# A change to a kernel

A Trainium2 kernel in raw Bass. Each change is traced through the code before it is run; then its result is given, and at the end why.

## The inputs

From the reference program:

~~~python
D_MODEL = 1024
BATCH = 1
SEQ = 256
DEPTH = 2
GRID_W = 64
CTX_LEN = 256
N_MIXERS = 4
Q_BLOCK = 128
ROPE_BASE = 10000.0
EPS = 1e-6
ADA_CHUNKS = 6
RET_HEADS = 4
RET_DK = D_MODEL // RET_HEADS
RET_DV = 2 * RET_DK
RET_CHUNK = 128
DIFF_HEADS = 8
DIFF_DH = D_MODEL // (2 * DIFF_HEADS)
DIFF_DV = 2 * DIFF_DH
NA_HEADS = 16
NA_DH = D_MODEL // NA_HEADS
NA_WIN_H = 8
NA_WIN_W = 16
MLA_HEADS = 16
MLA_Q_RANK = 256
MLA_KV_RANK = 128
MLA_NOPE = 64
MLA_ROPE = 32
MLA_V = 64
MLA_QK = MLA_NOPE + MLA_ROPE
FFN_HIDDEN = -(-8 * D_MODEL // (3 * 256)) * 256
HEAD_DIM = 64
ROT_DIM = HEAD_DIM // 4
ROPE_THETA = 500000.0
A_Q_HEADS = 8
A_KV_HEADS = 2
A_WINDOW = 128
B_GROUPS = ((128, 1), (512, 4), (2048, 16))
N_B_GROUPS = 3
B_HEADS_PER_GROUP = 4
D_FF = 4 * D_MODEL
PLE_DIM = 256
N_BRANCHES = 2
LN_EPS = 1e-5
DEEPNORM_ALPHA = (2 * DEPTH) ** 0.25
DEEPNORM_BETA = (8 * DEPTH) ** -0.25
A_Q_W = A_Q_HEADS * HEAD_DIM
A_KV_W = A_KV_HEADS * HEAD_DIM
B_W = B_HEADS * HEAD_DIM
def setup_inputs(seed=0):
    out = dict(first_inputs(seed))
    for name, value in second_inputs(seed + 1).items():
        if name != "x":
            out[name + "_2"] = value
    return out
def setup_inputs(seed=0):
    import zlib
    import numpy as np
    out = dict(_drawn_inputs(seed))
    spreads = {}
    factors = {'ret_norm_g': 8.0,
     'diff_q_norm_g': 8.0,
     'diff_k_norm_g': 8.0,
     'diff_lambda': 8.0,
     'diff_subln_g': 28.014,
     'b_gate_2': 8.0,
     'a_sink_2': 59.026,
     'w_branch_a_2': 3.319,
     'w_branch_b_2': 4.367,
     'b_ple_gate_2': 5.841}
    for name, (base, spread) in spreads.items():
        noise = np.random.default_rng([zlib.crc32(name.encode()), seed]).standard_normal(out[name].shape)
        drawn = base * np.exp(spread * noise) if base else spread * noise
        out[name] = __import__('jax').numpy.asarray(drawn.astype(out[name].dtype))
    for name, factor in factors.items():
        out[name] = (out[name] * factor).astype(out[name].dtype)
    return out
~~~

## The kernel

This version passes the check below. Parts that the changes do not touch are left out, as marked.

~~~python
import math
from contextlib import ExitStack
import concourse.bass as bass
from concourse import mybir
F32 = mybir.dt.float32
F32R = mybir.dt.float32r
ALU = mybir.AluOpType
ACT = mybir.ActivationFunctionType
AX = mybir.AxisListType
P = 128
D = 1024
KD = D // P
# ... lines 13 to 93 left out
    raw, fill, before, pair, pair_free, seen, held = [], [], [], [], [], {}, {}
# ... lines 95 to 114 left out
RAW_OF, RAW_FILL, RAW_BEFORE, PAIR_OF, PAIR_FREE = slots()
class Side:
    def __init__(self):
        self.split = self.loaded = 0
        self.seen = {}
    def count(self, name):
        return self.seen.get(name, 0)
    def next(self, name, n=1):
        self.seen[name] = self.count(name) + n
        return self.seen[name]
def sizes():
    out = [UNIT] * TOTAL_UNITS
    for name, m in NAMED:
        out[FIRST_AT[name]] = m
    return out
SIZES = sizes()
def build(nc, A, out):
    ctx = ExitStack()
    with ctx:
        at_byte = [16512]
        def sb(name, shape, dt=F32, word=None):
            o = at_byte[0] if word is None else word
            n = 4 * math.prod(shape[1:])
            if word is None:
                at_byte[0] += n
                assert at_byte[0] <= 229344
            return nc.alloc_sbuf_tensor_at(name, shape, dt, offset=o, align_bytes=4)
        ARENA = 9984 + UNIT
        arena_at = at_byte[0]
        arena = sb("arena", [P, ARENA])
        at_byte[0] -= 4 * UNIT
        raw = sb("raw", [P, RAW_SLOTS, UNIT])
        w_hi = sb("w_hi", [P, 2, UNIT], F32R)
        w_lo = sb("w_lo", [P, 2, UNIT], F32R)
        hT_at = at_byte[0]
        hT_hi = sb("hT_hi", [P, KD, 512], F32R)
        hT_lo = sb("hT_lo", [P, KD, 512], F32R)
        big_at = at_byte[0]
        big_hi = sb("big_hi", [P, 8192], F32R)
# ... lines 154 to 159 stand in the diff
        w3_lo = sb("w3_lo", [P, UNIT], F32R, big_at + 4 * (8192 + 6144))
        KDUP = sb("KDUP", [P, 2, 256], F32, big_at + 4 * 5632)
        RT = sb("RT", [P, 2, 256], F32, big_at + 4 * (8192 + 5632))
        SPLIT_HI = [w_hi[:, 0, :], w_hi[:, 1, :], w2_hi[:, :], w3_hi[:, :]]
        SPLIT_LO = [w_lo[:, 0, :], w_lo[:, 1, :], w2_lo[:, :], w3_lo[:, :]]
        const = sb("const", [P, C_HELD])
        cols = sb("cols", [P, 161])
        mod = sb("mod", [P, 2, 48, 2])
        ones = sb("ones", [P, P])
        dec = sb("dec", [P, 5, 8])
        lam = sb("lam", [P, 4])
        st = sb("st", [P, 176])
        ps = ctx.enter_context(nc.psum_tensor("ps", [P, 8, 512], F32))
        names = ["unit_used", "hi_ready", "lo_ready", "out_stored", "const_in", "vec_in", "x_in", "x2_in", "dec_in",
                 "lam_in", "const2_in", "mask_a", "mask_b", "sink_in", "p_in", "ln1_in", "ln2_in", "bple_in",
                 "ones_set", "silu_c", "dec_abs", "dec_exp", "dec_ready", "lam_arg", "lam_exp", "x_ready",
                 "sq_ready", "rv_ready", "rs_ready", "xn_ready", "roped", "mask_arg", "mask_exp", "var_ready",
                 "rstd_ready", "on_hi", "on_lo", "ident_in", "sz_set", "cols_full", "cols_read",
                 "xt_full", "xt_read", "xm_ready", "h_part", "front_used", "xc_in", "ada_used", "row_ready", "at_full",
                 "mod_ready", "qk_read", "g_read", "qkt_full", "qkt_read", "sc_full", "sc_read", "v_read",
                 "rpv_full", "on_ready", "ot_full", "ot_mul", "rg_full", "rg_read", "xa_read", "x0_ready",
                 "tile_full", "gm_ready", "diag_ready", "silu_ready", "hid_hi", "hid_lo", "f_full", "f_read0",
                 "f_read1", "f_sq", "sq_read", "n_var", "n_rt", "n_ready", "k_turned", "k_read", "d_scored",
                 "d_max", "d_exp", "d_mixed", "d_turned", "d_read", "o_full2", "o_read2", "o_sq2", "o_var2",
                 "o_rt2", "o_ready2", "ot_full2", "ot_hi2", "ot_lo2", "y_full", "x_tile", "x_full", "xh", "h_ready",
# ... lines 185 to 191 stand in the diff
        p_read = [sem["p_read0"], sem["p_read1"]]
        unit_in = {r: ctx.enter_context(nc.semaphore(f"unit_in{r}")) for r in range(1, RAW_SLOTS)}
        front_in = [ctx.enter_context(nc.semaphore(f"front_in{j}")) for j in range(8)]
        ada_in = [ctx.enter_context(nc.semaphore(f"ada_in{j}")) for j in range(2)]
        ident = const[:, C_IDENT:C_IDENT + P]
        dist = const[:, C_DIST:C_DIST + 384]
        def at(a, *dims):
            n = math.prod(dims)
            assert a + n <= ARENA
            v = arena[:, a:a + n]
            if len(dims) == 2:
                v = v.rearrange("p (a b) -> p a b", a=dims[0])
            if len(dims) == 3:
                v = v.rearrange("p (a b c) -> p a b c", a=dims[0], b=dims[1])
            return v
        def big(t, a, *dims):
            n = math.prod(dims)
            v = t[:, a:a + n]
            if len(dims) == 2:
                v = v.rearrange("p (a b) -> p a b", a=dims[0])
            if len(dims) == 3:
                v = v.rearrange("p (a b c) -> p a b c", a=dims[0], b=dims[1])
            return v
        X4, XN4 = at(0, 4, 1024), at(4096, 4, 1024)
        vec, vec2, lvec = at(8192, 128), at(8320, 128), at(8448, 256)
        XTL, XTC, XNB = at(9984, 8, 256), at(0, 8, 256), (4096, 6144, 5120, 7168)
        FRONT_IN = [sb(f"front{j}", [P, 4, 512], F32, big_at + 4 * UNIT * j)[:, :, :] for j in range(8)]
        EXTRA_IN = [FRONT_IN[3], FRONT_IN[7]]
        LATE_IN = [raw[:, 0, 512 * j:512 * (j + 1)].unsqueeze(1) for j in range(2)]
        ACC = raw[:, 0, :].rearrange("p (s m n) -> p s m n", s=2, m=2)
        def piece(c, j):
            if c < EARLY:
                return range(4 * j, 4 * j + 4), EXTRA_IN[j]
            return (j,), LATE_IN[j % 2]
        def rows_of(c):
            d, n = EXTRA[c]
            return (0,) if d and n >= 4 else (0, 1)
        def acc_of(c):
            return (ACC[:, c % 2], 2 * (c + 1)) if c < EARLY else (ACC[:, 1], 2 * EARLY + KD * (c + 1 - EARLY))
        SZ = const[:, C_SZ:C_SZ + 256].rearrange("p (k m) -> p k m", k=KD)
        def xm_word(m, c):
            return (4096 if c < 4 else 6144) + m * 1024 + (c % 4) * 256
        def xm(m, c):
            return at(xm_word(m, c), 256)
        def turned_at(b, c):
            return ps[:, b + c // 2, (c % 2) * 256:(c % 2) * 256 + 256]
        def head_banks(h):
            return (4, 0) if h % 2 == 0 else (0, 4)
        lprod = at(8704, 2, 64)
        GATE, DIAG, TMP = at(4096, 2, 1024), at(6144, 2048), at(6144, 4, 512)
        SILU = at(8192, 1024)
        QK, PT, QKT, ON = at(0, 4, 512), at(0, 6, 256), at(2048, 4, 512), at(2048, 4, 512)
        VN, GT, ROPE = at(4096, 4, 512), at(6144, 4, 512), at(9728, 256)
        G1, G2, T1, T2 = (at(8192 + 384 * n, 384) for n in range(4))
        DQT, DKT = at(4096, 4, 256), at(5120, 4, 512)
        KN, QN, RT2 = at(8192, 4, 512), at(10240, 2, 512), at(11264, 512)
        DV = [sb(f"DV{hf}", [P, 4, 512], F32, big_at + 4 * (8192 * hf + 2048))[:, :, :] for hf in range(2)]
        PTF = sb("PTF", [P, 2, 512], F32, big_at + 4 * 4096)[:, :, :]
        SQR = [sb(f"SQR{j}", [P, 512], F32, big_at + 4 * 512 * j)[:, :] for j in range(4)]
        GATE_A = sb("GATE_A", [P, 1024], F32, big_at + 4 * 5120)[:, :]
        DO = sb("DO", [P, 2, 512], F32, big_at + 4 * (8192 + 5120))[:, :, :]
        GATE_DIAG = at(3072, 1024)
        def dp(h):
            return at(8192 if h in (5, 7) else 2048, 4, 512)
        def turned_late(c):
            return ps[:, 4 + (c // 2 + 2) % 4, (c % 2) * 256:(c % 2) * 256 + 256]
        X2, QBT, KBT, GS = at(0, 2, 1024), at(2048, 6, 256), at(3584, 6, 256), at(5120, 16, 256)
        QAT, PA, KAT, NA, NB, SINK = at(6144, 4, 256), at(7168, 4, 512), at(9216, 2, 256), at(9728, 2, 512), at(10752, 2, 512), at(11776, 8)
        PB, MB = at(9216, 4, 512).rearrange("p (s q) n -> p s q n", q=2), at(11264, 768)
        MA = const[:, C2_GAIN + 128:C2_GAIN + 640]
        PIN = MA.rearrange("p (t n) -> p t n", t=2)
        QC, QS, KC, KS = (MA[:, n * P:(n + 1) * P] for n in range(4))
        LNG, LNB, BPLE = at(2048, 1024), at(3072, 1024), at(4096, 1024)
        HID, PGT, PLE = at(5120, 4, 512), at(7168, 2, 1024), at(9216, 2, 1024)
        V0, PT0, OT0, PIN0, HID0 = 0, 2048, 4096, 5632, 2048
# ... lines 267 to 272 stand in the diff
            return 11 * lay + r // 2 + 1
        block = ctx.enter_context(nc.Block())
        def kpn(w):
            return w.rearrange("(k p) n -> p k n", p=P)
        def token_rows(w):
            return w.rearrange("(p t) n -> p t n", t=2)
        def bcast(row, n):
            return row.to_broadcast([P, n])
        @block.sync
        def _(sp):
            s = Side()
            def load(view, n, part):
                u = s.loaded
                assert n == SIZES[u], (u, n, SIZES[u])
                r = RAW_OF[u]
                v = RAW_BEFORE[u]
                if v is not None:
                    sp.wait_ge(sem["lo_ready"], v + 1)
                for j in range(2):
                    sp.dma_start(view(raw[:, r, 0:n], j), part(j)).then_inc(unit_in[r], 16)
                s.loaded += 1
            def by_k(w, k0, nk, c0, n):
                b = [0, nk // 2, nk]
                load(lambda d, j: d.rearrange("p (k n) -> p k n", k=nk)[:, b[j]:b[j + 1], :], nk * n,
                     lambda j: kpn(w)[:, k0 + b[j]:k0 + b[j + 1], c0:c0 + n])
            def pair(w, c0, gap):
                load(lambda d, j: d.rearrange("p (k g n) -> p k g n", k=KD, g=2)[:, :, j, :], UNIT,
                     lambda j: kpn(w)[:, :, c0 + j * gap:c0 + j * gap + P])
            def part(w, k0, c0, gap):
                load(lambda d, j: d.rearrange("p (k g n) -> p k g n", k=4, g=2)[:, :, j, :], UNIT,
                     lambda j: kpn(w)[:, k0:k0 + 4, c0 + j * gap:c0 + j * gap + 256])
            sp.dma_start(const[:, 0:P], A["table"][:, 0:P]).then_inc(sem["ident_in"], 16)
            def modulation(j):
                for k0 in (0, 4):
                    f = 2 * j + k0 // 4
                    for k in (0, 2):
                        sp.dma_start(FRONT_IN[f][:, k:k + 2, :], kpn(A["ada_w"][0])[:, k0 + k:k0 + k + 2, FRONT[j] * 512:(FRONT[j] + 1) * 512]).then_inc(front_in[f], 16)
# ... lines 310 to 459 left out
        def _(act):
            s = Side()
            def split(n):
                while s.split < min(n, TOTAL_UNITS):
# ... lines 464 to 468 left out
                    act.activation(SPLIT_HI[PAIR_OF[u]][:, 0:m], raw[:, RAW_OF[u], 0:m], ACT.Copy).then_inc(sem["hi_ready"], 1)
# ... lines 470 to 481 left out
            def row(b, a, n):
                act.activation(at(a, 512), bank(b), ACT.Copy).then_inc(sem["row_ready"], 1)
# ... lines 484 to 507 left out
            def turned_x(t):
                act.wait_ge(sem["xt_full"], s.next("xt_full"))
                act.activation((XTC if t >= 2 else XTL)[:, :, (t % 2) * P:(t % 2 + 1) * P], bank((4, 6, 0, 2)[t], 2).rearrange("p (c n) -> p c n", c=KD), ACT.Copy).then_inc(sem["xt_read"], 1)
# ... lines 511 to 542 left out
            def on_hi(h):
# ... lines 544 to 546 left out
                act.activation(big_hi[:, h * 2048:(h + 1) * 2048], GT.rearrange("p a b -> p (a b)"), ACT.Copy).then_inc(sem["on_hi"], 1)
            for h in range(RH):
# ... lines 549 to 562 left out
                act.activation(QK[:, :, 0:256], ps[:, a:a + 4, 0:256], ACT.Copy)
                act.activation(QK[:, :, 256:512], ps[:, a:a + 4, 256:512], ACT.Copy, scale=RDK ** -0.5).then_inc(sem["qk_read"], 1)
# ... lines 565 to 570 left out
                act.activation(GT[:, 0:2, :], ps[:, a:a + 2, :], ACT.Silu).then_inc(sem["g_read"], 1)
                ahead(f"g0{h}")
                used(f"g1{h}")
                act.activation(GT[:, 2:4, :], ps[:, a + 2:a + 4, :], ACT.Silu).then_inc(sem["g_read"], 1)
                ahead(f"g1{h}")
                act.wait_ge(sem["qkt_full"], h + 1)
                act.activation(QKT[:, :, :], ps[:, b:b + 4, :], ACT.Copy).then_inc(sem["qkt_read"], 1)
                ahead(f"va{h}")
                used(f"vb{h}")
                act.activation(VN[:, :, :], ps[:, a:a + 4, :], ACT.Copy).then_inc(sem["v_read"], 1)
                ahead(f"vb{h}")
            def gate_rows(b, n):
                act.wait_ge(sem["rg_full"], s.next("rg_full"))
                act.activation(GATE.rearrange("p a b -> p (a b)"), bank(b, 4), ACT.Copy).then_inc(sem["rg_read"], 1)
# ... lines 585 to 624 left out
            def up(i):
# ... lines 626 to 633 left out
                act.activation(big_hi[:, c:c + 512], SILU[:, (i % 2) * 512:(i % 2 + 1) * 512], ACT.Copy).then_inc(sem["hid_hi"], 1)
# ... lines 635 to 663 left out
            def f_evict(n, dst):
# ... lines 665 to 670 left out
                act.activation(dst, bank(6 + n % 2), ACT.Copy).then_inc(f_read[n % 2], 1)
# ... lines 672 to 675 left out
            def q_turned(b):
                act.wait_ge(sem["k_turned"], s.next("k_turned"))
                act.activation(DQT.rearrange("p a b -> p (a b)"), bank(b, 2), ACT.Copy).then_inc(sem["k_read"], 1)
            def k_turned(b, t0):
                act.wait_ge(sem["k_turned"], s.next("k_turned"))
                act.activation(DKT[:, :, t0 * P:(t0 + 2) * P], bank(b, 2).rearrange("p (c n) -> p c n", c=4), ACT.Copy).then_inc(sem["k_read"], 1)
            def gate_row(dst, b):
                act.wait_ge(sem["rg_full"], s.next("rg_full"))
                act.activation(dst, bank(b, 2), ACT.Copy).then_inc(sem["rg_read"], 1)
# ... lines 685 to 691 left out
            def d_turned(h):
# ... lines 693 to 695 left out
                act.activation(PTF.rearrange("p a b -> p (a b)"), bank(4, 2), ACT.Copy).then_inc(sem["d_read"], 1)
# ... lines 697 to 769 left out
            o_norm(132, slice(0, 4))
# ... lines 771 to 785 left out
            o_norm(148, slice(0, 3))
# ... lines 787 to 789 left out
            o_norm(148, slice(3, 4))
# ... lines 791 to 820 left out
            def up1(i):
# ... lines 822 to 825 left out
                act.activation(v, bank(UP_BANK[i % 4])[:, 0:256], ACT.Silu).then_inc(sem["silu_ready"], 1)
# ... lines 827 to 829 left out
                act.activation(big_hi[:, a:a + 256], v, ACT.Copy).then_inc(sem["hid_hi"], 1)
            for i in range(2):
                used(f"f{i}")
                act.activation(SILU[:, i * 256:(i + 1) * 256].rearrange("p (t n) -> p t n", t=2),
                               bank(UP_BANK[i]).rearrange("p (t g n) -> p t g n", t=2, g=2)[:, :, 0, :], ACT.Silu).then_inc(sem["silu_ready"], 1)
                ahead4(f"f{i}")
            for i in range(2):
                act.wait_ge(sem["hid_turned"], i + 1)
                act.activation(big_hi[:, i * 256:(i + 1) * 256], bank(UP_BANK[i])[:, 0:256], ACT.Copy).then_inc(sem["hid_hi"], 1)
# ... lines 839 to 846 left out
            def layer(l):
# ... lines 848 to 856 left out
                def x_hi(t, b):
                    act.wait_ge(sem["x_full"], s.next("x_full"))
                    act.activation(h2_hi[:, :, t * P:(t + 1) * P], bank(b, 2).rearrange("p (c n) -> p c n", c=KD), ACT.Copy).then_inc(sem["xh"], 1)
                def half_done():
                    act.wait_ge(sem["in_half"], s.next("in_half"))
                def nat(dst, t, r):
                    act.activation(dst[:, t, :], bank(r % 2), ACT.Copy).then_inc(p_read[r % 2], 1)
                def nat_q(dst, b):
                    act.activation(dst[:, 1, :], bank(b), ACT.Copy).then_inc(sem["q_read"], 1)
                def turned(dst, b, n):
                    act.wait_ge(sem["t_full"], s.next("t_full"))
                    act.activation(dst.rearrange("p a b -> p (a b)"), bank(b, 2)[:, 0:n], ACT.Copy).then_inc(sem["t_read"], 1)
# ... lines 869 to 887 left out
                def pt_half(b, n, a):
                    act.wait_ge(sem["pt_full"], s.next("pt_full"))
                    act.activation(PT2[:, a:a + n * 512], bank(b, n), ACT.Copy).then_inc(sem["pt_act"], 1)
                def pt_half_b(h):
                    pt_half(6, 1, 1024 * h)
                def pv_hi_a(g):
                    act.wait_ge(sem["pv_full"], s.next("pv_full"))
                    act.activation(big_hi[:, OT0 + g * 512:OT0 + (g + 1) * 512], bank(2), ACT.Copy).then_inc(sem["pv_hi"], 1)
                def pv_hi_b(n):
                    act.wait_ge(sem["pv_full"], s.next("pv_full"))
                    a = OT0 + 1024 + n * 256
                    act.activation(big_hi[:, a:a + 256], bank(6)[:, 0:256], ACT.Copy).then_inc(sem["pv_hi"], 1)
                def v5(t):
                    act.activation(VB[:, t, 512:1024], bank((9 + t) % 2), ACT.Copy).then_inc(p_read[(9 + t) % 2], 1)
# ... lines 902 to 923 left out
                act.activation(KAT.rearrange("p a b -> p (a b)"), bank(4), ACT.Copy)
                act.activation(QBT[:, 0:2, :].rearrange("p a b -> p (a b)"), bank(5), ACT.Copy).then_inc(sem["t_read"], 1)
# ... lines 926 to 967 left out
                exponentials_b(0)
                exponentials_b(1)
                gate(5, 15)
                pv_hi_b(0)
                ahead("G5")
                gate(6, 16)
                pt_half_b(0)
                ahead("G6")
                pt_half_b(1)
                gate(7, 18)
                pv_hi_b(1)
                ahead("G7")
                ahead("BA0")
                act.wait_ge(sem["t_full"], s.next("t_full"))
                act.activation(big_hi[:, PIN0:PIN0 + 512], bank(4), ACT.Copy).then_inc(sem["ple_hi"], 1)
                ahead("BA1")
                act.wait_ge(sem["ple_full"], s.next("ple_full"))
                act.activation(PLE[:, 0, :], bank(2, 2), ACT.Copy, scale=0.5).then_inc(sem["ple_read"], 1)
                used("PL")
                act.activation(PLE[:, 1, :], bank(4, 2), ACT.Copy, scale=0.5).then_inc(sem["ple_read"], 1)
                ahead("PL")
                for i in range(4):
                    act.wait_ge(sem["mix_ready"], s.next("mix_ready"))
                    act.activation(big_hi[:, i * 512:(i + 1) * 512], GS[:, 2 * i:2 * i + 2, :].rearrange("p a b -> p (a b)"),
                                   ACT.Copy, scale=0.5).then_inc(sem["mix_hi"], 1)
                ahead("BB")
                rstd(0)
                split(base + AFTER["O"] + 2)
                x_hi(0, 6)
                split(base + AFTER["O"] + 4)
                rstd(1)
                x_hi(1, 0)
                act.wait_ge(sem["gl_ready"], s.next("gl_ready"))
                act.activation(PGT[:, 0, :], PGT[:, 0, :], ACT.Tanh, scale=0.5).then_inc(sem["gate_ready"], 1)
                ahead("PG")
                act.wait_ge(sem["gl_ready"], s.next("gl_ready"))
# ... lines 1004 to 1010 stand in the diff
                    act.activation(big_hi[:, a:a + 512], HID[:, n % 4, :], ACT.Copy).then_inc(sem["hid2_hi"], 1)
                up(0)
                up(1)
                for g in range(5):
                    up(2 * g + 2)
                    up(2 * g + 3)
                    ahead(f"D{g}")
                for n in range(12, 16):
                    up(n)
                ahead("D5")
                if l:
                    rstd(0)
                    rstd(1)
            for l in range(2):
                layer(l)
        @block.vector
        def _(dve):
            s = Side()
            drain = dve.drain
            op = dve.tensor_tensor
            ts = dve.tensor_scalar
            def flat(v):
                return v.rearrange("p a b -> p (a b)")
            def split(n):
                while s.split < min(n, TOTAL_UNITS):
                    u = s.split
                    m = SIZES[u]
                    dve.wait_ge(sem["hi_ready"], u + 1)
                    op(SPLIT_LO[PAIR_OF[u]][:, 0:m], raw[:, RAW_OF[u], 0:m],
                       SPLIT_HI[PAIR_OF[u]][:, 0:m].bitcast(F32), ALU.subtract).then_inc(sem["lo_ready"], 1)
                    s.split += 1
            def lo(dst, src, hi):
                return op(dst, src, hi.bitcast(F32), ALU.subtract)
            def used(name):
                dve.wait_ge(sem["unit_used"], FIRST_END[name])
            def ahead(name):
# ... lines 1047 to 1054 left out
            stt = dve.scalar_tensor_tensor
# ... lines 1056 to 1115 left out
            def mod_sums(b):
# ... lines 1117 to 1122 left out
                dve.tensor_reduce(m.rearrange("p j m -> p m j"), ps[:, b:b + r, :].rearrange("p m (j n) -> p m j n", j=4), AX.X, ALU.add)
                drain()
                op(m, m, bias, ALU.add).then_inc(sem["mod_ready"], 1)
            def weigh(n=1):
                for _ in range(n):
# ... lines 1128 to 1133 left out
                    for x, k in enumerate(ks):
                        if k:
                            drain()
                        for m in rows_of(c):
                            if k == 0:
                                i = ts(acc[:, m, :], rows[:, x, :], SZ[:, k, m:m + 1], None, ALU.mult)
                            else:
                                i = stt(out=acc[:, m, :], in0=rows[:, x, :], scalar=SZ[:, k, m:m + 1], in1=acc[:, m, :], op0=ALU.mult, op1=ALU.add)
# ... lines 1142 to 1192 left out
            for h in range(RH):
# ... lines 1194 to 1238 left out
                sc = ps[:, b:b + 3, :].rearrange("p b (h n) -> p (b h) n", h=2)
# ... lines 1240 to 1425 left out
            def d_max(h):
# ... lines 1427 to 1429 left out
                dve.tensor_reduce(st[:, 96 + a:100 + a], ps[:, 0:4, :], AX.X, ALU.max)
                drain()
                ts(st[:, 104 + a:108 + a], st[:, 96 + a:100 + a], -DDH ** -0.5, None, ALU.mult).then_inc(sem["d_max"], 1)
            def d_mix(h):
# ... lines 1434 to 1440 left out
                stt(out=st[:, b:b + 2], in0=sums[:, :, 0], scalar=lam[:, 0:1], in1=over[:, :, 1], op0=ALU.mult, op1=ALU.mult)
                drain()
                for q in range(2):
                    i = stt(out=dp(h)[:, 2 * q, :], in0=dp(h)[:, 2 * q + 1, :], scalar=st[:, b + q:b + q + 1], in1=dp(h)[:, 2 * q, :], op0=ALU.mult, op1=ALU.add)
# ... lines 1445 to 1462 left out
            def o_lo(b, a, n):
                dve.wait_ge(sem["ot_hi2"], s.next("ot_hi2"))
                stt(out=big_lo[:, a:a + n], in0=bank(b, 2)[:, 0:n], scalar=cols[:, V_SUB:V_SUB + 1], in1=big_hi[:, a:a + n].bitcast(F32),
# ... lines 1466 to 1518 left out
            o_var(132, slice(0, 4), 3)
            d_max(4)
            o_norm(132, slice(0, 4), 4)
# ... lines 1522 to 1534 left out
            o_var(148, slice(0, 3), 6)
            o_norm(148, slice(0, 3), 3)
# ... lines 1537 to 1539 left out
            o_var(148, slice(3, 4), 7)
            o_norm(148, slice(3, 4), 1)
# ... lines 1542 to 1560 left out
            def tile_split(t, c0):
                dve.wait_ge(sem["xm_ready"], s.next("xm_ready"))
                src = at(6144 + 1024 * t, 8, P)[:, c0:c0 + 2, :]
                hi, low = (v[:, c0:c0 + 2, t * P:(t + 1) * P] for v in (h2_hi, h2_lo))
# ... lines 1565 to 1589 left out
            for i in range(2):
                dve.wait_ge(sem["silu_ready"], 22 + i + 1)
                v = SILU[:, i * 256:(i + 1) * 256].rearrange("p (t n) -> p t n", t=2)
                op(v, v, bank(UP_BANK[i]).rearrange("p (t g n) -> p t g n", t=2, g=2)[:, :, 1, :], ALU.mult).then_inc(sem["gm_ready"], 1)
                ahead4(f"f{i}")
            for i in range(2):
                dve.wait_ge(sem["hid_hi"], 22 + i + 1)
                lo(big_lo[:, i * 256:(i + 1) * 256], bank(UP_BANK[i])[:, 0:256], big_hi[:, i * 256:(i + 1) * 256]).then_inc(sem["hid_lo"], 1)
            def up1(i):
                dve.wait_ge(sem["silu_ready"], 22 + i + 1)
                v = SILU[:, (i % 4) * 256:(i % 4 + 1) * 256]
                op(v, v, bank(UP_BANK[i % 4])[:, 256:512], ALU.mult).then_inc(sem["gm_ready"], 1)
# ... lines 1602 to 1643 left out
            def layer(l):
# ... lines 1645 to 1650 left out
                def x_lo(t, b):
                    dve.wait_ge(sem["xh"], s.next("xh"))
                    c = slice(t * P, (t + 1) * P)
                    lo(h2_lo[:, :, c], bank(b, 2).rearrange("p (c n) -> p c n", c=KD), h2_hi[:, :, c]).then_inc(sem["h_ready"], 1)
                def copied(r):
                    dve.wait_ge(p_read[r % 2], ring(l, r))
                def ln(t, gains, value):
# ... lines 1658 to 1669 left out
                    stt(out=X2[:, t, :], in0=X2[:, t, :], scalar=st[:, m:m + 1], in1=LNG, op0=ALU.subtract, op1=ALU.mult)
                    drain()
                    dve.wait_ge(sem["ln_rstd"], s.next("ln_rstd"))
                    stt(out=X2[:, t, :], in0=X2[:, t, :], scalar=st[:, 8 + t:9 + t], in1=LNB, op0=ALU.mult, op1=ALU.add).then_inc(sem["x_tile"], 1)
                def ln1(t, b):
                    drain()
                    stt(out=X2[:, t, :], in0=X2[:, t, :], scalar=ALPHA, in1=bank(b, 2), op0=ALU.mult, op1=ALU.add)
# ... lines 1677 to 1681 left out
                def maxima_a(g):
                    dve.wait_ge(sem["s_full"], s.next("s_full"))
                    op(PA, ps[:, 4:8, :], MA.unsqueeze(1).to_broadcast([P, 4, 512]), ALU.add).then_inc(sem["s_read"], 1)
# ... lines 1685 to 1689 left out
                    stt(out=m, in0=m, scalar=0.125, in1=snk, op0=ALU.mult, op1=ALU.max)
# ... lines 1691 to 1702 left out
                def maxima_b(h):
                    if h == 0:
                        dve.wait_ge(sem["s_full"], s.next("s_full"))
                    b = ps[:, 2 + 2 * h:4 + 2 * h, :]
# ... lines 1707 to 1728 left out
                def pv_lo_a(g):
                    dve.wait_ge(sem["pv_hi"], s.next("pv_hi"))
                    a = slice(OT0 + g * 512, OT0 + (g + 1) * 512)
                    lo(big_lo[:, a], bank(2), big_hi[:, a]).then_inc(sem["pv_read"], 1)
                def pv_lo_b(n):
                    dve.wait_ge(sem["pv_hi"], s.next("pv_hi"))
                    a = slice(OT0 + 1024 + n * 256, OT0 + 1280 + n * 256)
# ... lines 1736 to 1738 left out
                def branch_a(i, r):
                    stt(out=gs(2 * i), in0=gs(2 * i), scalar=1.0, in1=bank(r % 2), op0=ALU.add, op1=ALU.mult).then_inc(p_read[r % 2], 1)
# ... lines 1741 to 1833 left out
                def branch_b(i):
# ... lines 1835 to 1839 left out
                    stt(out=gs(8 + 2 * i), in0=gs(8 + 2 * i), scalar=1.0, in1=bank(UP_BANK[i]), op0=ALU.add, op1=ALU.mult)
                    drain()
                    op(gs(2 * i), gs(2 * i), gs(8 + 2 * i), ALU.add).then_inc(sem["mix_ready"], 1)
                def mix_lo(i):
                    dve.wait_ge(sem["mix_hi"], s.next("mix_hi"))
                    c = slice(i * 512, (i + 1) * 512)
                    stt(out=big_lo[:, c], in0=gs(2 * i), scalar=0.5, in1=big_hi[:, c].bitcast(F32), op0=ALU.mult, op1=ALU.subtract).then_inc(sem["mix_lo"], 1)
                for i in (0, 2):
                    branch_b(i)
                    branch_b(i + 1)
                    mix_lo(i)
                    mix_lo(i + 1)
                ahead("PL")
                ahead("BB")
                dve.wait_ge(sem["o_full"], s.next("o_full"))
                ln1(0, 2)
                split(base + AFTER["O"] + 2)
                x_lo(0, 6)
                split(base + AFTER["O"] + 3)
                used("O")
                ln1(1, 4)
                split(base + AFTER["O"] + 4)
                x_lo(1, 0)
                def gate_in(t):
                    op(PGT[:, t, :], bank(2 + 2 * t, 2), BPLE, ALU.add).then_inc(sem["gl_ready"], 1)
                def gated(t):
                    dve.wait_ge(sem["gate_ready"], s.next("gate_ready"))
                    stt(out=PGT[:, t, :], in0=PGT[:, t, :], scalar=1.0, in1=PLE[:, t, :], op0=ALU.add, op1=ALU.mult)
                    drain()
                    stt(out=X2[:, t, :], in0=X2[:, t, :], scalar=ALPHA, in1=PGT[:, t, :], op0=ALU.mult, op1=ALU.add)
                dve.wait_ge(sem["bple_in"], 16 * (l + 1))
                dve.wait_ge(sem["ple_read"], 2 * l + 2)
                dve.wait_ge(sem["pg_full"], s.next("pg_full"))
                gate_in(0)
                ahead("PG", 1)
                gated(0)
                ahead("PG")
# ... lines 1877 to 1884 stand in the diff
                    lo(big_lo[:, a:a + 512], HID[:, n % 4, :], big_hi[:, a:a + 512]).then_inc(sem["hid2_lo"], 1)
                up(0)
                gated(1)
                up(1)
                for g in range(5):
                    up(2 * g + 2)
                    up(2 * g + 3)
                    ahead(f"D{g}")
                for n in range(12, 16):
                    up(n)
                ahead("D5")
                dve.wait_ge(sem["dn_full"], s.next("dn_full"))
                ln2(0, 2, l)
                if l:
                    dve.wait_ge(sem["unit_used"], base + LAYER_UNITS)
                    ln2(1, 4, l)
            for l in range(2):
                layer(l)
        @block.tensor
        def _(pe):
            s = Side()
            def used(i):
                i.then_inc(sem["unit_used"], 1)
            def hT(k):
                return hT_hi[:, k, :], hT_lo[:, k, :]
            def h2(k):
                return h2_hi[:, k, :], h2_lo[:, k, :]
            def bigx(a, T):
                return lambda k: (big_hi[:, a + k * T:a + (k + 1) * T], big_lo[:, a + k * T:a + (k + 1) * T])
            def turn(out, src):
                return pe.transpose(out, src, ident[0:src.shape[0], 0:src.shape[0]])
            def unit(name, nk):
                u = FIRST_END[name] - 1
                pe.wait_ge(sem["hi_ready"], u + 1)
                return [w[PAIR_OF[u]][:, 0:SIZES[u]].rearrange("p (k n) -> p k n", k=nk) for w in (SPLIT_HI, SPLIT_LO)]
            def lows(name):
                pe.wait_ge(sem["lo_ready"], FIRST_END[name])
            def sums(b, w, k0):
                for k in range(4):
                    i = pe.matmul(ps[32 * k:32 * k + 32, b, :], SZ[:, k0 + k, :], w[:, k, :], start=(k0 == 0), stop=(k0 == 4))
                return i
            def chunk(j, b):
                for h in range(2):
                    pe.wait_ge(front_in[2 * j + h], 32)
                    i = sums(b, FRONT_IN[2 * j + h], 4 * h)
                i.then_inc(sem["front_used"], 1)
# ... lines 1931 to 1946 left out
            def strip(b, name, x, k0, nk, ks, first, last, tiles=range(4)):
# ... lines 1948 to 1951 left out
                lows(name)
# ... lines 1953 to 1959 left out
            def feature(b, name, j, c, n=512, part=None):
                w = unit(name, KD)
                out, js = bank(b)[:, c:c + n], slice(j * P, (j + 1) * P)
                for k in range(KD):
                    if part and k % 2 == 0:
                        pe.wait_ge(sem["h_part"], part + k // 2)
                    pe.matmul(out, w[0][:, k, js], hT(k)[0][:, c:c + n], start=(k == 0), stop=False)
                    pe.matmul(out, w[0][:, k, js], hT(k)[1][:, c:c + n], start=False, stop=False)
                lows(name)
                for k in range(KD):
                    i = pe.matmul(out, w[1][:, k, js], hT(k)[0][:, c:c + n], start=False, stop=(k == KD - 1))
# ... lines 1971 to 1989 left out
            chunk(1, 1)
# ... lines 1991 to 2001 left out
            chunk(2, 0)
            chunk(3, 1)
# ... lines 2004 to 2028 left out
            for h in range(RH):
# ... lines 2030 to 2061 left out
                sc = ps[:, b:b + 3, :].rearrange("p b (h n) -> p (b h) n", h=2)
# ... lines 2063 to 2118 left out
            def halves(name, js, c, part=None):
                p = 2 * (int(name[1:]) % 2)
                for j in js:
# ... lines 2122 to 2132 left out
            def up(i, js=(0, 1)):
                if js[0] == 0:
                    pe.wait_ge(sem["gm_ready"], i - 1)
                for j in js:
                    m = feature(2 * (i % 2) + j, f"u{i}", j, 0)
                if js[-1] == 1:
# ... lines 2139 to 2230 left out
            def d_scores(h):
                if h:
                    pe.wait_ge(sem["d_exp"], h)
                for q in range(2):
                    for m in range(2):
                        r = slice(64 * m, 64 * m + 64)
# ... lines 2237 to 2348 left out
            def up1_rows(i, t, part):
                w = unit(f"f{i}", KD)
                out = bank(UP_BANK[i])[:, t * 256:(t + 1) * 256]
                for k in range(KD):
                    if k % 2 == 0:
                        pe.wait_ge(sem["h_part"], part + k // 2)
                    high(out, h2(k), t, w[0][:, k, :], k == 0)
                lows(f"f{i}")
                for k in range(KD):
                    m = pe.matmul(out, h2(k)[0][:, t * P:(t + 1) * P], w[1][:, k, :], start=False, stop=(k == KD - 1))
                return m
            def up1(i):
# ... lines 2361 to 2365 left out
                for j in range(2):
                    out, js = bank(UP_BANK[i % 4])[:, j * 256:(j + 1) * 256], slice(j * P, (j + 1) * P)
                    for k in range(KD):
                        pe.matmul(out, w[0][:, k, js], h2(k)[0], start=(k == 0), stop=False)
                        pe.matmul(out, w[0][:, k, js], h2(k)[1], start=False, stop=False)
                    lows(f"f{i}")
                    for k in range(KD):
                        m = pe.matmul(out, w[1][:, k, js], h2(k)[0], start=False, stop=(k == KD - 1))
# ... lines 2374 to 2393 left out
            for i in range(2):
                pe.wait_ge(sem["gm_ready"], 22 + i + 1)
                for t in range(2):
                    m = turn(bank(UP_BANK[i])[:, t * P:(t + 1) * P], SILU[:, i * 256 + t * P:i * 256 + (t + 1) * P])
# ... lines 2398 to 2428 left out
            def layer(l):
# ... lines 2430 to 2435 left out
                def lows(w):
                    pe.wait_ge(sem["lo_ready"], w[2])
                def tile_rows(dst, t, w, x, k0, nk, start, stop):
                    for k in range(nk):
                        high(dst, x(k0 + k), t, w[0][:, k, :], start and k == 0)
                    lows(w)
# ... lines 2442 to 2444 left out
                def chunk(dst, w, j, x, nk):
                    js = slice(j * P, (j + 1) * P)
                    for k in range(nk):
                        pe.matmul(dst, w[0][:, k, js], x(k)[0], start=(k == 0), stop=False)
                        pe.matmul(dst, w[0][:, k, js], x(k)[1], start=False, stop=False)
                    lows(w)
                    for k in range(nk):
                        i = pe.matmul(dst, w[1][:, k, js], x(k)[0], start=False, stop=(k == nk - 1))
                    return i
# ... lines 2454 to 2458 left out
                def strip(name, t, b, signal=None):
                    for j in range(2):
                        w = unit(name, j, 4)
                        i = tile_rows(bank(b), t, w, h2, 4 * j, 4, j == 0, j == 1)
# ... lines 2463 to 2481 left out
                def scores_a(g):
                    for h0 in (0, 2):
                        for q in range(2):
                            for h in (h0, h0 + 1):
                                f, r = 2 * g + h // 2, slice(64 * (h % 2), 64 * (h % 2) + 64)
# ... lines 2487 to 2495 left out
                def values_a(g):
                    for hp in range(2):
                        for j in range(2):
                            for o in range(2):
                                a = (2 * (2 * hp + o) + j) * 256
                                i = pe.matmul(ps[64 * o:64 * o + 64, 2, hp * 256:(hp + 1) * 256], VB[:, j, g * P + 64 * o:g * P + 64 * o + 64], PT2[:, a:a + 256],
                                              start=(j == 0), stop=(j == 1))
                    i.then_inc(sem["pv_full"], 1)
                def scores_b(n):
                    for q in range(2):
                        for g in range(3):
                            k = slice(0, 256) if g == 0 else slice(q * P, (q + 1) * P)
                            c = slice(0, 256) if g == 0 else slice(P + g * P, 2 * P + g * P)
                            for h in range(2):
                                r = slice(64 * h, 64 * h + 64)
# ... lines 2511 to 2520 left out
                def values_b(n):
                    parts = [(0, j, j * 256, 0, 256) for j in range(2)]
                    parts += [(g, q, 256 + g * 256 + q * P, q * P, P) for g in (1, 2) for q in range(2)]
                    for m, (g, t, a0, c, size) in enumerate(parts):
                        for o in range(2):
                            f, a = 256 + (g * 4 + 2 * n + o) * 64, 1024 * o + a0
                            i = pe.matmul(ps[64 * o:64 * o + 64, 6, c:c + size], VB[:, t, f:f + 64], PT2[:, a:a + size], start=(m == 0), stop=(m == 5))
                    i.then_inc(sem["pv_full"], 1)
                def gate(g, r, js=(0, 1)):
                    if js[0] == 0:
                        ring_free(r)
                    w = unit(f"G{g}", 0, KD)
                    for j in js:
                        i = chunk(bank(r % 2)[:, j * 256:(j + 1) * 256], w, j, h2, KD)
                    if js[-1] == 1:
                        used(i)
                def branch_a(n, half, r):
                    ring_free(r)
                    w = unit(f"BA{n}", 0, 4)
                    for j in range(2):
                        i = chunk(bank(r % 2)[:, j * 256:(j + 1) * 256], w, 2 * half + j, bigx(OT0, 256), 4)
# ... lines 2542 to 2548 left out
                tile_rows(bank(1), 0, w, h2, 0, 4, True, False)
                x_turned(1, 6)
                w = unit("S1", 1, 4)
                tile_rows(bank(1), 0, w, h2, 4, 4, False, True).then_inc(sem["in_half"], 1)
# ... lines 2553 to 2627 left out
                def embedded(t):
                    w = unit("PL", 0, 2)
                    for c in range(2):
                        b, cs = bank(2 + 2 * t + c), slice(c * 512, (c + 1) * 512)
# ... lines 2632 to 2634 left out
                        lows(w)
                        for k in range(2):
                            i = pe.matmul(b, xs[k][0], w[1][:, k, cs], start=False, stop=(k == 1))
                    return i
                embedded(0).then_inc(sem["ple_full"], 1)
                used(embedded(1))
                w = unit("BB", 0, 2)
                pv_read(4)
                pe.wait_ge(p_read[0], ring(l, 20))
                pe.wait_ge(p_read[1], ring(l, 21))
                for j in range(8):
                    i = chunk(bank(UP_BANK[j // 2])[:, (j % 2) * 256:(j % 2 + 1) * 256], w, j, bigx(OT0 + 1024, 256), 2)
                    if j == 7:
                        used(i)
                    elif j % 2:
                        i.then_inc(sem["bb_full"], 1)
                pe.wait_ge(sem["ple_read"], 2 * l + 2)
                for j, (c, k0) in enumerate(((0, 0), (1, 0), (0, 4), (1, 4))):
                    if c == 0:
                        pe.wait_ge(sem["mix_lo"], 4 * l + 2 + k0 // 2)
                    w = unit("O", j, 4)
                    i = tile_rows(bank(2 + c), 0, w, bigx(0, 256), k0, 4, k0 == 0, k0 == 4)
                i.then_inc(sem["o_full"], 1)
                for j, (c, k0) in enumerate(((0, 0), (1, 0), (0, 4), (1, 4))):
                    if j == 3:
                        x_turned(0, 6)
                    w = unit("O", j, 4)
                    used(tile_rows(bank(4 + c), 1, w, bigx(0, 256), k0, 4, k0 == 0, k0 == 4))
                x_split()
                for j, (c, k0) in enumerate(((0, 0), (0, 4), (1, 0), (1, 4))):
                    if j == 3:
                        x_turned(1, 0)
                    w = unit("PG", j, 4)
                    i = tile_rows(bank(2 + c), 0, w, h2, k0, 4, k0 == 0, k0 == 4)
                i.then_inc(sem["pg_full"], 1)
                x_split()
                for j, (c, k0) in enumerate(((0, 0), (0, 4), (1, 0), (1, 4))):
# ... lines 2672 to 2682 stand in the diff
                    return big_hi[:, a:a + 256], big_lo[:, a:a + 256]
                def down(g):
                    pe.wait_ge(sem["hid2_lo"], 16 * l + 2 * g + 2)
                    if g == 0:
                        pe.wait_ge(sem["gl_ready"], 2 * l + 2)
                    for c in range(2):
                        w = unit(f"D{g}", c, 4)
                        for t in range(2):
                            i = tile_rows(bank(2 + 2 * t + c), t, w, hid, 4 * g, 4, g == 0, False)
                        used(i)
                up(0)
                up(1)
                for g in range(5):
                    up(2 * g + 2)
                    up(2 * g + 3)
                    down(g)
                for n in range(12, 16):
                    up(n)
                down(5)
                pe.wait_ge(sem["hid2_lo"], 16 * l + 16)
                for t in range(2):
                    for j, (c, g) in enumerate(((0, 6), (0, 7), (1, 6), (1, 7))):
                        if l == 0 and t == 1 and j == 3:
                            x_turned(0, 6)
                        w = unit("DQ", j, 4)
                        i = tile_rows(bank(2 + 2 * t + c), t, w, hid, 4 * g, 4, False, g == 7)
                        if t:
                            used(i)
                    if t == 0:
                        i.then_inc(sem["dn_full"], 1)
            for l in range(2):
                layer(l)
def table():
    import numpy as np
    f = np.float32
    t = np.zeros((P, C_ALL), f)
# ... lines 2719 to 2764 left out
~~~

## The check

Each version is built for the chip and then run in the instruction-level simulator with its race detector on. The run must end, and the outputs must be finite and agree with the reference within bounds. A version can fail by a data race, a semaphore race, a deadlock, NaN or inf, wrong values, a read of memory that it has not written, or a refusal by the build. The simulator fills memory that was never written with NaN and refuses most reads of bytes that still belong to an earlier tile.

## Change 1, to the kernel above

~~~diff
--- before.py
+++ after.py
@@ -154,6 +154,7 @@
         big_lo = sb("big_lo", [P, 8192], F32R)
         h2_hi = sb("h2_hi", [P, KD, 256], F32R, hT_at)
         h2_lo = sb("h2_lo", [P, KD, 256], F32R, hT_at + 4 * 2048)
+        h2_both = sb("h2_both", [P, 2, KD, 256], F32R, hT_at)
         w2_hi = sb("w2_hi", [P, UNIT], F32R, hT_at + 4 * 4096)
         w2_lo = sb("w2_lo", [P, UNIT], F32R, hT_at + 4 * 6144)
         w3_hi = sb("w3_hi", [P, UNIT], F32R, big_at + 4 * 6144)
@@ -185,7 +186,7 @@
                  "hid_free", "hid_turned", "in_half", "p_read0", "p_read1", "q_read", "in_ready", "t_full", "t_read", "ple_hi",
                  "s_full", "s_read", "s_max", "s_exp", "s_ready", "pt_full", "pt_act", "pt_dve", "pv_full", "pv_hi",
                  "pv_read", "ba_full", "bb_full", "mix_ready", "mix_hi", "mix_lo", "ple_full", "ple_read", "o_full",
-                 "pg_full", "gl_ready", "gate_ready", "up_read", "sq2_ready", "hid2_hi", "hid2_lo", "dn_full",
+                 "pg_full", "gl_ready", "gate_ready", "up_low", "up_read", "sq2_ready", "hid2_hi", "hid2_lo", "dn_full",
                  "ln_var", "ln_rstd"]
         sem = {n: ctx.enter_context(nc.semaphore(n)) for n in names}
         f_read = [sem["f_read0"], sem["f_read1"]]
@@ -267,6 +268,7 @@
         VB = sb("VB", [P, 2, 1024], F32, big_at + 4 * V0)[:, :, :]
         PT2 = sb("PT2", [P, 2048], F32, big_at + 4 * PT0)[:, :]
         UP_BANK = (6, 7, 0, 1)
+        UP_PAIR = (6, 0)
         def bank(n, k=1):
             return ps[:, n:n + k, :].rearrange("p b n -> p (b n)")
         def ring(lay, r):
@@ -1004,7 +1006,7 @@
                 act.activation(PGT[:, 1, :], PGT[:, 1, :], ACT.Tanh, scale=0.5).then_inc(sem["gate_ready"], 1)
                 def up(n):
                     used(f"U{n}")
-                    act.activation(HID[:, n % 4, :], bank(UP_BANK[n % 4]), ACT.Relu).then_inc(sem["up_read"], 1)
+                    act.activation(HID[:, n % 4, :].rearrange("p (j n) -> p j n", j=2), ps[:, UP_PAIR[n % 2]:UP_PAIR[n % 2] + 2, 256:512], ACT.Copy).then_inc(sem["up_low"], 1)
                     ahead(f"U{n}")
                     act.wait_ge(sem["sq2_ready"], s.next("sq2_ready"))
                     a = HID0 + (n % 8) * 512
@@ -1877,8 +1879,11 @@
                 used("PG")
                 gate_in(1)
                 def up(n):
-                    dve.wait_ge(sem["up_read"], s.next("up_read"))
-                    op(HID[:, n % 4, :], HID[:, n % 4, :], HID[:, n % 4, :], ALU.mult).then_inc(sem["sq2_ready"], 1)
+                    dve.wait_ge(sem["up_low"], s.next("up_low"))
+                    h = HID[:, n % 4, :].rearrange("p (j n) -> p j n", j=2)
+                    op(h, h, ps[:, UP_PAIR[n % 2]:UP_PAIR[n % 2] + 2, 0:256], ALU.add).then_inc(sem["up_read"], 1)
+                    drain()
+                    stt(out=h, in0=h, scalar=0.0, in1=h, op0=ALU.max, op1=ALU.mult).then_inc(sem["sq2_ready"], 1)
                     ahead(f"U{n}")
                     dve.wait_ge(sem["hid2_hi"], s.next("hid2_hi"))
                     a = HID0 + (n % 8) * 512
@@ -2672,11 +2677,16 @@
                     w = unit("PG", j, 4)
                     used(tile_rows(bank(4 + c), 1, w, h2, k0, 4, k0 == 0, k0 == 4))
                 def up(n):
-                    if n >= 4:
-                        pe.wait_ge(sem["up_read"], 16 * l + n - 3)
+                    if n >= 2:
+                        pe.wait_ge(sem["up_read"], 16 * l + n - 1)
                     w = unit(f"U{n}", 0, KD)
                     for j in range(2):
-                        i = chunk(bank(UP_BANK[n % 4])[:, j * 256:(j + 1) * 256], w, j, h2, KD)
+                        out, js = ps[:, UP_PAIR[n % 2] + j, :].rearrange("p (a n) -> p a n", a=2), slice(j * P, (j + 1) * P)
+                        for k in range(KD):
+                            pe.matmul(out, w[0][:, k, js], h2_both[:, :, k, :], start=(k == 0), stop=False)
+                        lows(w)
+                        for k in range(KD):
+                            i = pe.matmul(out[:, 0, :], w[1][:, k, js], h2(k)[0], start=False, stop=(k == KD - 1))
                     used(i)
                 def hid(k):
                     a = HID0 + (k % 16) * 256
~~~

### Trace

1. The hunks, in order.
- Hunk 1 adds `h2_both`, F32R, shape [P, 2, 8, 256], at `hT_at`, over `h2_hi` and `h2_lo`.
- Hunk 2 adds the semaphore `up_low`.
- Hunk 3 adds `UP_PAIR = (6, 0)`.
- Hunk 4 (ScalarE `up`) replaces the Relu of one bank by a Copy of columns 256:512 of two banks into `HID[:, n % 4, :]`; it increments `up_low`.
- Hunk 5 (VectorE `up`) waits on `up_low`, adds columns 0:256 of the pair, increments `up_read`, drains, then forms max(h, 0) * h.
- Hunk 6 (TensorE `up`) writes bank `UP_PAIR[n % 2] + j`, with a 512-column matmul on `h2_both` and a 256-column one on `h2(k)[0]`; the wait becomes `16 * l + n - 1` from n = 2.

2. Layout of `h2_both`. It holds 2 × 8 × 256 = 4096 words. Index [0, k] lies at word 256k, which is `h2_hi[:, k, :]`. Index [1, k] lies at 2048 + 256k, which is `h2_lo[:, k, :]` (`hT_at + 4 * 2048`). The end at word 4096 is where `w2_hi` begins. With `word` given, `sb` does not move `at_byte`, so no space is added.

3. Who writes these bytes? ScalarE `x_hi` writes `h2_hi[:, :, t * P:(t + 1) * P]` and VectorE `x_lo` writes `h2_lo[:, :, c]`, for t = 0 and 1, so all 4096 words are written, as F32R. Nothing writes under the name `h2_both`. It is a fixed-address raw tensor, not a pool tile, and the bytes are the ones that it is meant to read. Whether the simulator treats an aliased name as a read of foreign bytes is not printed. The `arena`/`raw` overlap and `EXTRA_IN` show aliases, but each printed one is written and read under one name: `VB`, `PT2`, `KDUP` and `h2_hi` over `hT_hi` all take over bytes by writing them. `h2_both` is the first printed name that is read without its own write.

4. Following step 3. The stated rule is that the simulator refuses most reads of bytes that still belong to an earlier tile. The bytes at `hT_at` were last written as `h2_hi` and `h2_lo`. The first matmul of `up(0)` in layer 0 reads `h2_both[:, :, 0, :]`, words 0 to 255 and 2048 to 2303. Their last writers are `x_hi` and `x_lo`, through other tensors. No line of the diff retargets `x_hi`, `x_lo` or `tile_split` to `h2_both`, and `h2_hi` and `h2_lo` stay separate allocations, not views of it. By the rule as stated, this read is of bytes that belong to another tensor, on every schedule.

5. Ordering of that read. TensorE runs `x_split()` twice before `up(0)`, and the PG matmuls on tile 1 already read `h2`. The body of `x_split` is left out. The data read is the same as `chunk` read at this place; the concern of step 4 is ownership alone.

6. Matmul shapes. `out` is [128, 2, 256] fp32, 512 contiguous columns, exactly one 2 KiB bank, the limit in the Trainium skill, "PSUM — Partial Sum Buffer". The moving operand is [128, 2, 256] with a step of 2048 elements inside the partition row of 4096; dim 0 alone carries partitions, and 2048 fits the 16-bit step.

7. Accumulation. k = 0 has `start=True` and writes all 512 columns, so all bits are set. k = 1 to 7 add. The low pass adds `w[1]` × hi onto columns 0:256 with `start=False`. j = 0 and j = 1 now use different banks, so no start clears an open group. Columns 0:256 hold w_hi·h_hi + w_lo·h_hi, columns 256:512 hold w_hi·h_lo. Their sum is the three terms of `chunk`. Columns 256:512 never see `stop=True`; the same skill page gives the last-matmul flag no effect on hardware.

8. Values. ScalarE puts bank pair+j columns 256:512 at `HID` columns 256j onward, the old layout of chunk j. VectorE adds columns 0:256 with one PSUM input only. Then `stt` gives max(h, 0) * h, which equals relu(h)². The arithmetic agrees.

9. Bank reuse within a layer. n = 0 writes banks 6, 7; n = 1 banks 0, 1; n = 2 banks 6, 7 after `up_read` ≥ 1, the VectorE add of n = 0, which waited on `up_low` 1, the ScalarE read. For n = 9: `up_read` ≥ 8, the add of n = 7, banks 0, 1. For n = 15, l = 1: 30, the add of n = 13. Each layer gives 16 increments from one engine, so counts are unambiguous. ScalarE and VectorE never read a bank together, since VectorE waits on `up_low`.

10. First use of banks 7 and 1 comes one and two trips earlier. Bank 7 was last read by `x_lo(0, 6)` and `branch_b(1)`; banks 0, 1 by `x_lo(1, 0)`. Both `x_lo` calls increment `h_ready`, follow `branch_b` on the in-order VectorE queue, and precede the `x_split()` calls by name. That covers them if `x_split` waits on `h_ready`, a line left out.

11. Last reads. VectorE is now the last reader: n = 14 on banks 6, 7, n = 15 on 0, 1. TensorE waits `hid2_lo` ≥ `16 * l + 16` before DQ and `x_turned(0, 6)`; that increment follows both adds through `sq2_ready` and `hid2_hi`. Closed.

12. Neighbours on VectorE. The add and the `stt` are separated by `drain()`. The add reads `HID` after `up_low`. ScalarE's write to slot n % 4 at trip n against `lo` of trip n − 4: `used(U n)` follows TensorE's wait on the add of n − 2, which is later on the VectorE queue than that `lo`, with drains between. For n = 4: `lo` of trip 0, drain in trips 1; ordered.

13. Deadlock? TensorE `up(2)` needs the add of n = 0. VectorE reaches it after `gated(0)` and `gate_in(1)`, which need only PG work. `up(3)` needs the add of n = 1, after `gated(1)` and `up(0)`'s `ahead("U0")`, whose split needs a free pair. The bodies of `ahead` are left out. Units U0 and U1 are released without `up_read`, and a split following U n reusing pairs of units up to n is satisfiable. ScalarE's `up(n)` still needs `used(U n)` before its `ahead`. No cycle shows in the printed lines.

14. Weighing. Shapes, sums, bank order and semaphore counts close. The open item is step 4: `h2_both` is read with no write under its name, over bytes owned by `h2_hi` and `h2_lo`. It is met at the first matmul of `up(0)` in layer 0 on every schedule, ahead of any possible stall in step 13. The forecast is a refused read of another tensor's bytes; a pass follows if ownership is tracked by address only.

Verdict before the run: it reads memory that it has not written, or goes out of bounds (chance of passing: 40 in 100).

### Result

The version read memory that it had not written, or went out of bounds.

~~~text
RuntimeError: Attempt to read data for sbuf tensor h2_both_59 (id: 16) accessed memory that's potentially conflicting with
  - h2_hi_57 (line 141, 
~~~

## Trying a fix

Step 4 found it: `h2_both_59` in the message is the name read by `up(0)`, and `h2_hi_57` is the separate allocation holding those bytes; line 141 belongs to the latter, and the message is cut there. One allocation must own writes and reads, so both halves become its views.

~~~diff
--- before.py
+++ after.py
@@ -153,7 +153,7 @@
         big_hi = sb("big_hi", [P, 8192], F32R)
         big_lo = sb("big_lo", [P, 8192], F32R)
-        h2_hi = sb("h2_hi", [P, KD, 256], F32R, hT_at)
-        h2_lo = sb("h2_lo", [P, KD, 256], F32R, hT_at + 4 * 2048)
         h2_both = sb("h2_both", [P, 2, KD, 256], F32R, hT_at)
+        h2_hi = h2_both[:, 0, :, :]
+        h2_lo = h2_both[:, 1, :, :]
         w2_hi = sb("w2_hi", [P, UNIT], F32R, hT_at + 4 * 4096)
         w2_lo = sb("w2_lo", [P, UNIT], F32R, hT_at + 4 * 6144)
~~~

`x_hi`, `x_lo` and `tile_split` now write through views of `h2_both`, so the wide matmul reads bytes of its own tensor. Word offsets and the space total stay the same, and printed uses only slice the views. Left-out uses might need a tensor handle instead. The old fault may also hide a complaint about columns 256:512, which no matmul with `stop=True` writes, or a bank ordering fault in left-out `x_split`. A pass is likely. Chance of passing: 82 in 100.

The patched version passed the check.

The run confirms that reads through `h2_both` pass once `h2_hi` and `h2_lo` are its views; the patched version was not run on a chip. Addresses, operands and order are unchanged, so the patch only quiets the check while the program does the same as before. It adds no wait and gives up nothing of the change. The forecast's three worries, a left-out use needing a handle, columns 256:512 without `stop=True` and a bank ordering fault in left-out `x_split`, did not show.

## Why change 1 failed

The rule comes from the check's description and the message: most reads through one tensor of bytes that belong to another tensor are refused, and this matmul's read is one of them. The kernel that passed before the change read these words as `h2_hi` and `h2_lo`, the names that wrote them.

By the code the bytes read are the intended ones, at the place where `chunk` read them, so only the checker objects; no run on a chip is shown.

The trace in hindsight. Step 4 decided it. Step 3's "each printed one is written and read under one name" rested on left-out lines: no use of `KDUP` is printed, the one printed write that names `VB` (`v5`) covers columns 512:1024 only, and `FRONT_IN`, `MA` and others were not traced. The runs settle step 14's doubt: ownership goes by tensor, not address alone, since the patched version reads the same addresses and passes. Steps 5, 10 and 13 rested on the unprinted `x_split` and `ahead`; the patched version keeps those lines, so in the simulator the early use of banks 7 and 1 raises no race and no stall. No second fault showed.

To carry over. When a change adds an SBUF tensor at a fixed address over existing tensors in order to read them as one operand, check that its bytes are written under that tensor before the first read; views of a single allocation meet this, a separate allocation that nothing writes does not.
